# A change to a kernel

A Trainium2 kernel in raw Bass. Each change is traced through the code before it is run; then its result is given, and at the end why.

## The inputs

From the reference program:

~~~python
D_MODEL = 1024
BATCH = 1
SEQ = 512
DEPTH = 1
N_HEADS = 8
HEAD_DIM = 64
V_DIM = 2 * HEAD_DIM
QK_WIDTH = N_HEADS * 2 * HEAD_DIM
ATTN_WIDTH = N_HEADS * V_DIM
Q_BLOCK = 128
SSM_WIDTH = D_MODEL // 2
SSM_GROUP = 16
SSM_GROUPS = SSM_WIDTH // SSM_GROUP
SSM_STATE = 64
DT_MIN = 1e-3
DT_MAX = 1e-1
D_FF = 4 * D_MODEL
N_BUCKETS = 32
MAX_DISTANCE = 128
EPS = 1e-6
IN_WIDTH = 2 * QK_WIDTH + ATTN_WIDTH + SSM_WIDTH + 2 * D_MODEL
SPLITS = [QK_WIDTH, 2 * QK_WIDTH, 2 * QK_WIDTH + ATTN_WIDTH,
          2 * QK_WIDTH + ATTN_WIDTH + SSM_WIDTH,
          2 * QK_WIDTH + ATTN_WIDTH + SSM_WIDTH + D_MODEL]
kernel_name = 'hybrid_diffattn_s5_gated_block'
~~~

The reference program's inputs, by name, type and shape:

~~~text
x: float32 [1, 512, 1024]
g_mix: float32 [1, 1024]
w_in: float32 [1, 1024, 5632]
lambda_q1: float32 [1, 64]
lambda_k1: float32 [1, 64]
lambda_q2: float32 [1, 64]
lambda_k2: float32 [1, 64]
subln_g: float32 [1, 128]
rel_bias: float32 [32, 8]
ssm_a_re: float32 [1, 32, 64]
ssm_a_im: float32 [1, 32, 64]
ssm_log_dt: float32 [1, 32]
ssm_b_re: float32 [1, 32, 64, 16]
ssm_b_im: float32 [1, 32, 64, 16]
ssm_c_re: float32 [1, 32, 16, 64]
ssm_c_im: float32 [1, 32, 16, 64]
ssm_d: float32 [1, 512]
w_glu: float32 [1, 512, 2048]
w_out: float32 [1, 1024, 1024]
g_mlp: float32 [1, 1024]
w1: float32 [1, 1024, 4096]
w2: float32 [1, 4096, 1024]
g_final: float32 [1024]
~~~

## The kernel

This version passes the check below. Parts that the changes do not touch are left out, as marked.

~~~python
import math
from contextlib import ExitStack
import numpy as np
import concourse.bass as bass
from concourse import mybir
from concourse.alu_op_type import AluOpType as ALU
ACT = mybir.ActivationFunctionType
F32 = mybir.dt.float32
F32R = mybir.dt.float32r
P = 128
SEQ, D_MODEL = 512, 1024
N_HEADS, HEAD_DIM, V_DIM = 8, 64, 128
SSM_WIDTH, SSM_GROUP, SSM_GROUPS, SSM_STATE = 512, 16, 32, 64
# ... lines 14 to 18 left out
TOK = SEQ // P
KT = D_MODEL // P
UT = SSM_WIDTH // P
PAIRS = SSM_GROUPS // 2
CHUNK = 8
CHUNKS = SEQ // CHUNK
TAPS = 2 * CHUNK - 1
BIAS_W = 640
SKEW = 32
BLOCKS = N_HEADS * TOK
RING = 4
# ... lines 30 to 41 left out
def bucket_onehot():
    rel = SEQ - 1 - np.arange(BIAS_W)
# ... lines 44 to 49 left out
def build(nc, x, g_mix, w_in, lambda_q1, lambda_k1, lambda_q2, lambda_k2, subln_g, rel_bias,
# ... lines 51 to 54 left out
    at = {"next": base}
    def sb(name, shape, dt=F32, offset=None):
        size = 4 * int(np.prod(shape[1:]))
        if offset is None:
            offset = at["next"]
            at["next"] += (size + 31) // 32 * 32
        at[name] = offset
        return nc.alloc_sbuf_tensor_at(name, list(shape), dt, offset=offset)
    def sem(name):
        return ctx.enter_context(nc.semaphore(name))
    ident = sb("ident", [P, P])
    hT_hi = sb("hT_hi", [P, KT, SEQ], F32R)
    hT_lo = sb("hT_lo", [P, KT, SEQ], F32R)
    raw = sb("raw", [P, RING, 1024])
    w_hi = sb("w_hi", [P, RING, 1024], F32R)
    w_lo = sb("w_lo", [P, RING, 1024], F32R)
    mixA = sb("mixA", [P, TOK, D_MODEL])
    V = sb("V", [P, TOK, D_MODEL])
    u_sb = sb("u_sb", [P, TOK, SSM_WIDTH])
    u_nat = sb("u_nat", [P, CHUNK, PAIRS, SSM_GROUP])
    BT = sb("BT", [P, PAIRS, 2, P])
# ... lines 76 to 83 stand in the diff
    mag = sb("mag", [P, 5, PAIRS])
    powers = sb("powers", [P, CHUNK + 1, 2, PAIRS])
    pw = sb("pw", [P, 2, 2, PAIRS])
    pwt = sb("pwt", [P, 4, 4, PAIRS])
    mag8 = sb("mag8", [P, 3, PAIRS])
    eye16 = sb("eye16", [P, SSM_GROUP])
    cols = sb("cols", [P, 2 * KT + UT])
    gsub = sb("gsub", [P, V_DIM])
    ssq = sb("ssq", [P, TOK, N_HEADS])
    rsub = sb("rsub", [P, TOK, N_HEADS])
    ms = sb("ms", [P, 3, 2, TOK])
    rstd = sb("rstd", [P, 3, TOK])
    rstd2 = sb("rstd2", [P, TOK])
    mx = sb("mx", [P, 2, 2])
    nmx = sb("nmx", [P, 2, 2])
    sums = sb("sums", [P, 2, 2])
    rinv = sb("rinv", [P, 8, 2])
    cfac = sb("cfac", [P, 2, 1])
    nlam = sb("nlam", [P, 4])
    osq = sb("osq", [P, V_DIM])
# ... lines 104 to 110 stand in the diff
    c_pk = sb("c_pk", [P, 2, PAIRS, SSM_GROUP], offset=pt + 16384)
    oneh = sb("oneh", [N_BUCKETS, BIAS_W], offset=pt + 18432)
    frow = sb("frow", [N_HEADS, BIAS_W], offset=pt + 20992)
    cols_nat = sb("cols_nat", [2 * KT + UT, P], offset=pt + 23552)
    E_re = sb("E_re", [P, PAIRS, CHUNKS], offset=pt)
    E_im = sb("E_im", [P, PAIRS, CHUNKS], offset=pt + 4096)
    bbd = sb("bbd", [P, 2, PAIRS, 32], offset=pt + 8192)
    decay = sb("decay", [P, PAIRS, CHUNKS], offset=pt + 12288)
    lamv = sb("lamv", [P, 2, 2, HEAD_DIM], offset=at["BT"])
    rb = sb("rb", [N_BUCKETS, N_HEADS], offset=at["BT"] + 1024)
    dtt = sb("dtt", [PAIRS, 2, 2], offset=at["BT"] + 1088)
    BL = sb("BL", [P, PAIRS, 2, CHUNK, SSM_GROUP], offset=at["mixA"])
    bt = sb("bt", [P, 4, PAIRS, SSM_GROUP], offset=at["S"])
    Bb = sb("Bb", [P, 2, PAIRS, SSM_GROUP], offset=at["S"] + 4096)
# ... lines 125 to 130 stand in the diff
    y_rows = sb("y_rows", [P, TOK, PAIRS, 2, SSM_GROUP], offset=at["u_sb"])
    em = sb("em", [P, 2, PAIRS, CHUNKS // 2], offset=pt + 16384)
    rt = sb("rt", [P, 4, PAIRS * CHUNKS], offset=at["CL"])
    CLx = sb("CLx", [P, 2, PAIRS, CHUNK * SSM_GROUP], offset=at["u_sb"])
    Sx = sb("Sx", [P, 2, PAIRS, CHUNKS], offset=at["CL"] + 8192)
    y_sb = sb("y_sb", [P, CHUNK, PAIRS, SSM_GROUP], offset=at["CL"])
# ... lines 137 to 143 stand in the diff
    raw2 = sb("raw2", [P, RING, 1024], offset=at["u_sb"])
    T1_w = sb("T1_w", [P, 2, 1024], offset=at["UTc"])
    xg = sb("xg", [P, TOK, 512], offset=at["UTc"])
    fa_hi = sb("fa_hi", [P, 7, TILES, 256], F32R, offset=at["mixA"])
    fa_lo = sb("fa_lo", [P, 7, TILES, 256], F32R, offset=at["S"])
    fr = sb("fr", [P, 2, SEQ], offset=at["mixA"] + 28672)
    diag = sb("diag", [P, TOK, P], offset=at["mixA"] + 28672)
    ones = sb("ones", [P, P], offset=at["mixA"] + 28672 + 2048)
    fs = sb("fs", [P, 2, 2, SEQ], offset=at["CL"])
    gfin = sb("gfin", [P, D_MODEL], offset=at["CL"] + 8192)
    fsum = sb("fsum", [P, 4, 256], offset=at["CL"] + 12288)
    whole = sb("whole", [P, 2, SEQ], offset=at["CL"] + 12288)
    junk = sb("junk", [P, 512], offset=at["wT"])
    rows_rstd = sb("rows_rstd", [P, SEQ], offset=at["wT"] + 2048)
    ps = ctx.enter_context(nc.psum_tensor("ps", [P, 8, 512], F32))
    g1_col, g2_col, d_col = cols[:, 0:KT], cols[:, KT:2 * KT], cols[:, 2 * KT:2 * KT + UT]
    u_dram = nc.dram_tensor("u_dram", [SEQ, SSM_WIDTH], F32, kind="Internal").ap()
    y_dram = nc.dram_tensor("y_dram", [SEQ, SSM_WIDTH], F32, kind="Internal").ap()
    taps_dram = nc.dram_tensor("taps_dram", [SSM_WIDTH, TAPS * SSM_GROUP], F32, kind="Internal").ap()
    frow_dram = nc.dram_tensor("frow_dram", [N_HEADS, SKEW, BIAS_W], F32, kind="Internal").ap()
    x_in = [sem(f"x_in{t}") for t in range(TOK)]; cols_in = sem("cols_in"); x_again = sem("x_again")
    out_stored = sem("out_stored")
    raw2_in = [sem(f"raw2_in{i}") for i in range(RING)]
    diag_set = sem("diag_set"); rstd_spread = sem("rstd_spread"); rows_rstd_set = sem("rows_rstd_set")
    f_sum = sem("f_sum"); t1_in = sem("t1_in"); t1_sum = sem("t1_sum"); t2_sum = sem("t2_sum"); t3_sum = sem("t3_sum"); t4_sum = sem("t4_sum"); plus_done = sem("plus_done"); whole_set = sem("whole_set"); p1_joined = sem("p1_joined"); p6_joined = sem("p6_joined")
    c12_joined = sem("c12_joined"); p7_joined = sem("p7_joined"); c22_joined = sem("c22_joined"); c21_joined = sem("c21_joined")
    consts_in = sem("consts_in"); prm_in = sem("prm_in"); gfin_in = sem("gfin_in")
    frow_out = sem("frow_out"); frow_done = sem("frow_done"); frow_mm = sem("frow_mm")
    bias_in = [sem(f"bias_in{i}") for i in range(2)]
    raw_in = [sem(f"raw_in{i}") for i in range(RING)]
    w_hi_done = sem("w_hi_done"); w_lo_done = sem("w_lo_done"); unit_used = sem("unit_used")
    ident_set = sem("ident_set"); tiles_set = sem("tiles_set")
    x_squared = sem("x_squared"); x_sq = sem("x_sq"); ms_sum = sem("ms_sum")
    scale_ready = sem("scale_ready"); x_rt = sem("x_rt"); x_rstd = sem("x_rstd"); x_scaled = sem("x_scaled")
    turned = sem("turned"); hT_hi_done = sem("hT_hi_done"); hT_lo_done = sem("hT_lo_done")
    u_ready = sem("u_ready"); u_copied = sem("u_copied")
    nat_ready = sem("nat_ready"); nat_copied = sem("nat_copied"); nat_added = sem("nat_added")
    gates_done = sem("gates_done"); zt_used = sem("zt_used")
    cols_turned = sem("cols_turned"); cols_copied = sem("cols_copied")
    prep = sem("prep"); lam_dots = sem("lam_dots"); args_ready = sem("args_ready")
    prm_ready = sem("prm_ready"); prm_copied = sem("prm_copied"); prep_act = sem("prep_act")
    prm_turned = sem("prm_turned")
    bb_done = sem("bb_done"); bb_spread = sem("bb_spread"); spread_set = sem("spread_set"); c_turned = sem("c_turned"); c_packed = sem("c_packed")
    u_stored = sem("u_stored"); u_loaded = sem("u_loaded"); u_paired = sem("u_paired"); ut_turned = sem("ut_turned"); ut_copied = sem("ut_copied")
    BL_done = sem("BL_done"); bt_turned = sem("bt_turned"); bt_copied = sem("bt_copied"); CL_done = sem("CL_done")
    taps_mm = sem("taps_mm"); taps_set = sem("taps_set"); taps_stored = sem("taps_stored"); toep_in = sem("toep_in")
    drive_mm = sem("drive_mm"); drive_read = sem("drive_read"); states_done = sem("states_done")
    CL_kept = sem("CL_kept"); CL_crossed = sem("CL_crossed"); S_turned = sem("S_turned")
# ... lines 192 to 199 stand in the diff
    f_relu = sem("f_relu"); f_hi_done = sem("f_hi_done")
    f_sq = sem("f_sq"); f_lo_done = sem("f_lo_done"); out_ready = sem("out_ready"); gained = sem("gained")
    rows_gained = sem("rows_gained"); last_gained = sem("last_gained"); row2_ready = sem("row2_ready"); out_ready_hi = sem("out_ready_hi")
    block = ctx.enter_context(nc.Block())
    def col_unit(w, c0):
        return w[:, c0:c0 + P].rearrange("(k p) n -> p k n", p=P)
    def row_unit(w, r0, c0):
        return w[r0:r0 + 2 * P, c0:c0 + 512].rearrange("(k p) n -> p k n", p=P)
    def unit_source(u):
        if u < U_V:
            return row_unit(w_in, 256 * u, COL_U)
        if u < U_GA:
            return row_unit(w_in, 256 * ((u - U_V) % 4), COL_V + 512 * ((u - U_V) // 4))
        if u < U_QK:
            return row_unit(w_in, 256 * ((u - U_GA) % 4), COL_GA + 512 * ((u - U_GA) // 4))
        if u < U_GS:
# ... lines 216 to 227 left out
    def down_source(c, m):
        x, y = ((0, 0), (0, 1), (1, 1), (1, 0))[m // 2]
        r0 = 1024 * c + 512 * (m % 2)
        rows = w2[r0:r0 + 512, 512 * y:512 * y + 512].rearrange("(k x p) n -> x p k n", x=2, p=P)
        return rows[x]
# ... lines 233 to 257 left out
    def product_done(eng, c, j, t):
        if t == 0:
            eng.wait_ge(nat_ready, NATS + PRODUCTS * c + turn_of(c, j) + 1)
        else:
            eng.wait_ge(unit_used, product_unit(c, j, 1) + 1)
    def last_unit(c):
        if c < 2:
            return U_V + 4 * c + 3
        if c < 4:
            return U_GA + 4 * (c - 2) + 3
        if c < 6:
            return U_GS + 4 * (c - 4) + 3
        if c < 10:
            return U_GLU + 2 * (c - 6) + 1
        return U_OUT + 4 * (c - 10) + 3
    def qk_bank(v):
# ... lines 274 to 280 stand in the diff
        return ps[:, bank, c0:c0 + P * (i + 1)]
    def paired(n):
        return n < TOK * (N_HEADS - 1)
# ... lines 284 to 290 stand in the diff
        return (6, 7, 4, 5)[n]
    def turn_y_bank(k):
        return (5, 6, 7, 4)[k]
    def turn_bank(g, k):
        if g == 2 and k >= 4:
            return k - 4
        return (B_T + k) % 8 if g == 0 else B_T + k % 4
    def wait_rows(eng, c, t):
        if t < TOK - 1:
            eng.wait_ge(nat_ready, (TOK - 1) * c + t + 1)
        else:
            eng.wait_ge(unit_used, last_unit(c) + 1)
    @block.sync
    def _(sp):
        for t in range(TOK):
            sp.dma_start(mixA[:, t, :], x[0, P * t:P * t + P, :]).then_inc(x_in[t], 16)
        def load_raw(u):
            if u >= RING:
                sp.wait_ge(w_lo_done, u - RING + 1)
            dst = raw[:, u % RING, :]
            src = unit_source(u)
            sp.dma_start(dst.rearrange("p (k n) -> p k n", k=src.shape[1]), src).then_inc(raw_in[u % RING], 16)
        def load_bias(h):
            if h >= 2:
                sp.wait_ge(score_read, 2 * TOK * (h - 1))
# ... lines 316 to 318 left out
            for p0 in range(0, P, SKEW):
                src = bass.AP(frow_dram.tensor, h * SKEW * BIAS_W + P - 1 - p0, [[BIAS_W - 1, SKEW], [1, SEQ]])
                sp.dma_start(bias[p0:p0 + SKEW, h % 2, :], src).then_inc(bias_in[h % 2], 16)
        for u in range(RING):
            load_raw(u)
        for src, dst in ((ssm_log_dt[0].rearrange("(i two) -> i two", two=2), dtt[:, 0, :]),
                         (ssm_a_re[0].rearrange("(i two) s -> i (two s)", two=2), prm[:, 0, :]),
                         (ssm_a_im[0].rearrange("(i two) s -> i (two s)", two=2), prm[:, 1, :])):
            sp.dma_start(dst, src).then_inc(prm_in, 16)
        for src, dst in ((bass.AP(subln_g.tensor, 0, [[0, P], [1, V_DIM]]), gsub[:, :]),
                         (bass.AP(lambda_q1.tensor, 0, [[0, P], [1, HEAD_DIM]]), lamv[:, 0, 0, :]),
                         (bass.AP(lambda_k1.tensor, 0, [[0, P], [1, HEAD_DIM]]), lamv[:, 0, 1, :]),
                         (bass.AP(lambda_q2.tensor, 0, [[0, P], [1, HEAD_DIM]]), lamv[:, 1, 0, :]),
                         (bass.AP(lambda_k2.tensor, 0, [[0, P], [1, HEAD_DIM]]), lamv[:, 1, 1, :]),
# ... lines 333 to 339 left out
            sp.dma_start(dst, src).then_inc(consts_in, 16)
        def load_u():
            sp.wait_ge(u_stored, 16)
            for g2 in range(2):
                src = bass.AP(u_dram.tensor, 256 * g2, [[CHUNK * SSM_WIDTH, CHUNKS], [SSM_WIDTH, CHUNK], [1, 256]])
                dst = u_nat[64 * g2:64 * g2 + 64, :, :, :].rearrange("p t i h -> p t (i h)")
                sp.dma_start(dst, src).then_inc(u_loaded, 16)
        def store_taps():
            sp.wait_ge(taps_set, 2 * UT)
            sp.dma_start(taps_dram.rearrange("(b p) n -> p b n", p=P), taps[:, :, :]).then_inc(taps_stored, 16)
        def load_toep():
# ... lines 351 to 353 left out
            for t in range(CHUNK):
                src = bass.AP(taps_dram.tensor, SSM_GROUP * (CHUNK - 1 - t),
                              [[row, SSM_GROUP], [SSM_GROUP * row, SSM_GROUPS], [1, P]])
                sp.dma_start(toep[SSM_GROUP * t:SSM_GROUP * t + SSM_GROUP, :, :], src).then_inc(toep_in, 16)
# ... lines 358 to 361 left out
        def turn_states():
            sp.wait_ge(states_done, 2)
            for g2 in range(2):
                for ri in range(2):
                    sp.dma_start(Sx[64 * ri:64 * ri + 64, g2, :, :], S[64 * g2:64 * g2 + 64, ri, :, :]).then_inc(S_turned, 16)
        def move_y():
            sp.wait_ge(y_copied, UT)
            for g2 in range(2):
                dst = bass.AP(y_dram.tensor, 256 * g2, [[CHUNK * SSM_WIDTH, CHUNKS], [SSM_WIDTH, CHUNK], [1, 256]])
                src = y_sb[64 * g2:64 * g2 + 64, :, :, :].rearrange("p t i h -> p t (i h)")
                sp.dma_start(dst, src).then_inc(y_stored, 16)
# ... lines 373 to 375 left out
        for u in range(RING, U_MLP):
# ... lines 377 to 394 left out
            if U_QK + 6 <= u < U_QK + 6 + 2 * (N_HEADS - 2) and u % 2 == 0:
                load_bias((u - U_QK - 6) // 2 + 2)
            if u == U_OUT:
                sp.wait_ge(y_mm, UT)
# ... lines 399 to 401 left out
        def load_block(m, src):
            landed = raw_in[m] if m < RING else raw2_in[m - RING]
            sp.dma_start(raw_slot(m).rearrange("p (k n) -> p k n", k=src.shape[1]), src).then_inc(landed, 16)
        for c in range(CHUNKS_FF):
            for n in range(UPS):
                if c == 0 and n < RING:
                    sp.wait_ge(w_lo_done, U_MLP + n - RING + 1)
                elif c == 0:
                    sp.wait_ge(y_turned, UT)
# ... lines 411 to 439 left out
    def _(pool):
# ... lines 441 to 448 left out
        for u in range(U_V):
            pool.wait_ge(w_hi_done, u + 1)
            nc.gpsimd.tensor_tensor(w_lo[:, u % RING, :], raw[:, u % RING, :],
                                    w_hi[:, u % RING, :].bitcast(F32), ALU.subtract).then_inc(w_lo_done, 1)
# ... lines 453 to 494 left out
    def _(act):
        def col(src):
            return src.rearrange("(k p) -> k p", p=P)
        act.wait_ge(tiles_set, 2)
        nc.scalar.activation(osq[:, 0:1], eps_t[:, :], ACT.Sqrt)
        for src, dst in ((col(g_mix[0]), cols_nat[0:KT, :]), (col(g_mlp[0]), cols_nat[KT:2 * KT, :]),
                         (col(ssm_d[0]), cols_nat[2 * KT:, :])):
            act.dma_start(dst, src).then_inc(cols_in, 16)
# ... lines 503 to 510 left out
        nc.scalar.activation(cols[:, :], ps[:, turn_bank(0, KT - 1), 0:2 * KT + UT],
# ... lines 512 to 553 left out
        def copy_c():
            for ri in range(2):
                act.wait_ge(c_turned, ri + 1)
                for g2 in range(2):
                    rows = slice(64 * g2, 64 * g2 + 64)
                    src = ps[rows, 4 + ri, :].rearrange("p (t j g h) -> p (t j) g h", t=UT, g=2, h=SSM_GROUP)
                    nc.scalar.activation(c_pk[rows, ri, :, :], src[:, :, g2, :], ACT.Identity).then_inc(c_packed, 1)
        def copy_ut():
            for n in range(UT):
# ... lines 563 to 565 left out
        def keep_cl():
            act.wait_ge(CL_done, 2)
            for g2 in range(2):
                rows = slice(64 * g2, 64 * g2 + 64)
                nc.scalar.activation(CLx[rows, g2, :, :], CL[rows, g2, :, 1:CHUNK + 1, :].rearrange("p i t h -> p i (t h)"),
                                     ACT.Identity).then_inc(CL_kept, 1)
        def copy_bt(ri):
            for n in range(UT):
                act.wait_ge(bt_turned, UT * ri + n + 1)
# ... lines 575 to 577 left out
        for u in range(U_V, U_QK):
            split_hi(u + 2)
            c, last = (u - U_V) // 4, (u - U_V) % 4 == 3
            if u == U_V + 2:
                act.wait_ge(frow_out, 2)
                act.dma_start(frow_dram, frow[:, :].unsqueeze(1).to_broadcast([N_HEADS, SKEW, BIAS_W])).then_inc(frow_done, 16)
# ... lines 584 to 592 left out
            if last:
                for t in range(TOK):
                    wait_rows(act, c, t)
                    if c < 2:
                        nc.scalar.activation(V[:, t, 512 * c:512 * c + 512], ps[:, t, :],
                                             ACT.Identity).then_inc(nat_copied, 1)
                    else:
                        if c == 2:
                            act.wait_ge(bt_turned, 2 * UT)
                        nc.scalar.activation(mixA[:, t, 512 * (c - 2):512 * (c - 1)], ps[:, t, :], ACT.Tanh,
                                             scale=0.5).then_inc(nat_copied, 1)
        def copy_qk(v):
            act.wait_ge(unit_used, U_QK + v + 1)
            h = v // 2
            if h >= 2:
                act.wait_ge(score_ready, TOK * (h - 1))
# ... lines 609 to 615 stand in the diff
            L = P * (n % TOK + 1)
            act.wait_ge(nmax_ready, n + 1)
            for m in range(2):
                nc.scalar.activation(Pm[:, n % 2, m, 0:L], Pm[:, n % 2, m, 0:L], ACT.Exp,
                                     bias=nmx[:, n % 2, m:m + 1],
                                     accum_out=sums[:, n % 2, m:m + 1]).then_inc(exp_done, 1)
        def copy_wT(n):
            L = P * (n % TOK + 1)
            beside = paired(n) and n % TOK == 0
            act.wait_ge(wT_ready, n + (2 if beside else 1))
            if n >= 2:
                act.wait_ge(pv_done, n - 1)
            c0 = P if paired(n) and n % TOK == 1 else 0
            nc.scalar.activation(wT[:, n % 2, 0:L], ps[:, turned_bank(n), c0:c0 + L], ACT.Identity).then_inc(wT_copied, 1)
        def copy_y(b):
            act.wait_ge(y_mm, b + 1)
# ... lines 632 to 650 left out
        for a in range(0, BLOCKS, 2):
            h, i = a // TOK, a % TOK
            if i == 0 and 1 <= h <= UT:
# ... lines 654 to 660 left out
            if h < N_HEADS - 1:
# ... lines 662 to 682 left out
        square_o(N_HEADS - 1)
# ... lines 684 to 686 left out
        for u in range(U_GS + 4, U_GLU):
            split_hi(u + 2)
            if u == U_GS + 4:
                for k in range(UT):
# ... lines 691 to 693 left out
                for k in range(UT):
                    act.wait_ge(gelu_done, k + 1)
                    nc.scalar.activation(gT_hi[:, k, :], yg[:, k, :], ACT.Identity).then_inc(gT_hi_done, 1)
# ... lines 697 to 732 left out
        def step_hi(g, src):
            act.wait_ge(unit_used, U_MLP + g - RING + 1)
            nc.scalar.activation(w_hi[:, g % RING, :], src, ACT.Identity).then_inc(w_hi_done, 1)
# ... lines 736 to 751 left out
        def f_hi(c, n):
            q, b = n // 2, (n // 2) % 2
            act.wait_ge(f_sq, UPS * c + n + 1)
            if n % 2 == 0:
                out, src = fa_hi[:, A11, q, :], fs[:, b, 0, 0:256]
            else:
                out, src = fa_hi[:, A12:A22 + 1, q, :], fs[:, b, 1, :].rearrange("p (a t) -> p a t", a=2)
            nc.scalar.activation(out, src, ACT.Identity).then_inc(f_hi_done, 1)
# ... lines 760 to 833 left out
    def _(dve):
        steps = [0]
        def link(ins):
            steps[0] += 1
            ins.then_inc(prep, 1)
        def settle():
            dve.wait_ge(prep, steps[0])
        TT, TS, STT = nc.vector.tensor_tensor, nc.vector.tensor_scalar, nc.vector.scalar_tensor_tensor
        def turn_lo(g, k, gain):
            dve.wait_ge(hT_hi_done, KT * g + k + 1)
            src, hi = ps[:, turn_bank(g, k), :], hT_hi[:, k, :].bitcast(F32)
            if gain is None:
                ins = TT(hT_lo[:, k, :], src, hi, ALU.subtract)
            else:
                ins = STT(out=hT_lo[:, k, :], in0=src, scalar=gain[:, k:k + 1], in1=hi,
                          op0=ALU.mult, op1=ALU.subtract)
            ins.then_inc(hT_lo_done, 1)
# ... lines 851 to 861 left out
        def split_lo(n=1):
            for _ in range(n):
# ... lines 864 to 868 left out
                TT(w_lo[:, u % RING, :], raw[:, u % RING, :], w_hi[:, u % RING, :].bitcast(F32),
                   ALU.subtract).then_inc(w_lo_done, 1)
# ... lines 871 to 896 left out
        link(STT(out=prow(RED), in0=prow(TURNS), scalar=-C1, in1=prow(TH), op0=ALU.mult, op1=ALU.add))
        settle()
        link(STT(out=prow(RED), in0=prow(TURNS), scalar=-C2, in1=prow(RED), op0=ALU.mult, op1=ALU.add))
        settle()
        link(STT(out=prow(RED), in0=prow(TURNS), scalar=-C3, in1=prow(RED), op0=ALU.mult, op1=ALU.add))
# ... lines 902 to 904 left out
        STT(out=prow(ABS), in0=prow(RED), scalar=-1.0, in1=prow(RED), op0=ALU.mult,
# ... lines 906 to 927 left out
        link(TT(prow(CI), prow(T0), prow(T1), ALU.subtract))
# ... lines 929 to 938 left out
        TS(frow[:, 0:512], ps[0:N_HEADS, 5, :], 1.0, None, ALU.mult).then_inc(frow_out, 1)
        TS(frow[:, 512:BIAS_W], ps[0:N_HEADS, 6, 0:BIAS_W - 512], 0.0, MASKED, ALU.mult, ALU.add).then_inc(frow_out, 1)
        link(TT(nlam[:, 0:1], nlam[:, 3:4], nlam[:, 2:3], ALU.subtract))
# ... lines 942 to 952 left out
        TT(Bb[:, 0, :, :], bt[:, 0, :, :], bt[:, 1, :, :], ALU.subtract).then_inc(bb_done, 1)
        TT(Bb[:, 1, :, :], bt[:, 2, :, :], bt[:, 3, :, :], ALU.add).then_inc(bb_done, 1)
        def times(out_re, out_im, a_re, a_im, b_re, b_im, n):
# ... lines 956 to 961 left out
            link(TT(out_re, t[0], t[1], ALU.subtract))
# ... lines 963 to 986 left out
        TT(BL[:, :, 0, :, :], BL[:, :, 0, :, :], bl_t[:, 0, :, :, :], ALU.subtract).then_inc(BL_done, 1)
# ... lines 988 to 993 left out
        for ri in range(2):
            for g2 in range(2):
                rows, cols = slice(64 * g2, 64 * g2 + 64), slice(16 * g2, 16 * g2 + 16)
                TS(bbd[rows, ri, :, cols], Bb[rows, ri, :, :], 1.0, None, ALU.mult).then_inc(bb_spread, 1)
        split_lo()
        dve.wait_ge(c_packed, 4)
        dve.wait_ge(ut_turned, UT)
# ... lines 1001 to 1009 left out
        link(TT(CL[:, 0, :, :, :], CL[:, 0, :, :, :], cl_t[:, :, :, :], ALU.subtract))
# ... lines 1011 to 1015 left out
        STT(out=CL[:, 1, :, :, :], in0=CL[:, 1, :, :, :], scalar=-1.0, in1=cl_t[:, :, :, :],
            op0=ALU.mult, op1=ALU.subtract).then_inc(CL_done, 2)
# ... lines 1018 to 1022 left out
        for lv in range(3):
            link(TT(pwt[:, 0, 0, :], s_re, s_re, ALU.mult))
            link(TT(pwt[:, 1, 0, :], s_im, s_im, ALU.mult))
            link(STT(out=pw[:, lv % 2, 1, :], in0=s_re, scalar=2.0, in1=s_im, op0=ALU.mult, op1=ALU.mult))
            settle()
            link(TT(pw[:, lv % 2, 0, :], pwt[:, 0, 0, :], pwt[:, 1, 0, :], ALU.subtract))
# ... lines 1029 to 1040 left out
        for lv in range(levels):
# ... lines 1042 to 1051 left out
            link(STT(out=q_im, in0=p_re, scalar=2.0, in1=p_im, op0=ALU.mult, op1=ALU.mult))
            settle()
            link(TT(E_re[:, :, n:2 * n], a, b, ALU.subtract))
            link(TT(q_re, pwt[:, 0, 0, :], pwt[:, 1, 0, :], ALU.subtract))
# ... lines 1056 to 1065 left out
        TS(taps[:, :, own:], ps[:, B_S, :].rearrange("p (b n) -> p b n", b=UT), 1.0, None, ALU.mult).then_inc(taps_set, UT)
        dve.wait_ge(taps_set, UT)
        for b in range(UT):
            at0 = taps[:, b, own:own + SSM_GROUP]
            STT(out=at0, in0=eye16[:, :], scalar=d_col[:, b:b + 1], in1=at0, op0=ALU.mult,
# ... lines 1071 to 1080 left out
        for k, (src, e) in enumerate(((in_re, er), (in_im, ei), (in_im, er), (in_re, ei))):
            TT(t[k], src, e, ALU.mult).then_inc(drive_read, 1)
# ... lines 1083 to 1085 left out
        link(TT(t[2], t[2], t[3], ALU.subtract))
# ... lines 1087 to 1091 left out
        settle()
        link(TT(t[0], t[1], er, ALU.mult))
        link(TT(t[2], t[3], ei, ALU.mult))
        dve.wait_ge(taps_stored, 16)
        link(nc.vector.memset(S[:, :, :, 0:1], 0.0))
        settle()
        link(TT(t[1], t[1], ei, ALU.mult))
        link(TT(t[3], t[3], er, ALU.mult))
        def chunks(ap):
            return ap.rearrange("p (i c) -> p i c", c=CHUNKS)[:, :, 0:CHUNKS - 1]
        TT(S[:, 0, :, 1:], chunks(t[0]), chunks(t[2]), ALU.subtract).then_inc(states_done, 1)
        settle()
        TT(S[:, 1, :, 1:], chunks(t[1]), chunks(t[3]), ALU.add).then_inc(states_done, 1)
        def gate_a(c):
            for t in range(TOK):
                dve.wait_ge(nat_copied, TOK * (2 + c) + t + 1)
# ... lines 1108 to 1117 stand in the diff
            dve.wait_ge(score_ready, scores_needed(n))
            dve.wait_ge(bias_in[h % 2], 16 * (P // SKEW) * (h // 2 + 1))
            if n >= 2:
                dve.wait_ge(wT_ready, n - 1)
            for m in range(2):
                nc.vector.tensor_tensor_reduce(
                    out=Pm[:, n % 2, m, 0:L], in0=score_place(n, m),
                    in1=bias[:, h % 2, SEQ - L:SEQ], scale=1.0, scalar=-3e38,
                    op0=ALU.add, op1=ALU.max, accum_out=mx[:, n % 2, m:m + 1]).then_inc(score_read, 1)
            dve.wait_ge(score_read, 2 * n + 2)
            TS(nmx[:, n % 2, :], mx[:, n % 2, :], -1.0, None, ALU.mult).then_inc(nmax_ready, 1)
        def post(n):
            L = P * (n % TOK + 1)
            dve.wait_ge(exp_done, 2 * n + 2)
            nc.vector.reciprocal(rinv[:, n % 8, :], sums[:, n % 2, :]).then_inc(att_step, 1)
            dve.wait_ge(att_step, 3 * n + 1)
            STT(out=cfac[:, n % 2, :], in0=rinv[:, n % 8, 1:2], scalar=sums[:, n % 2, 0:1], in1=nlam[:, 0:1],
                op0=ALU.mult, op1=ALU.mult).then_inc(att_step, 1)
            dve.wait_ge(att_step, 3 * n + 2)
            STT(out=Pm[:, n % 2, 0, 0:L], in0=Pm[:, n % 2, 1, 0:L], scalar=cfac[:, n % 2, :],
# ... lines 1138 to 1161 stand in the diff
                split_lo_to(U_GS + 4)
            if a == BLOCKS - 2:
                split_lo_to(U_GS + 6)
        gate_o(N_HEADS - 1)
        def gate_s(c):
            for t in range(TOK):
                dve.wait_ge(nat_copied, TOK * (4 + c) + t + 1)
                g = mixS[:, t, 512 * c:512 * c + 512]
                TS(g, g, 0.25, 0.25, ALU.mult, ALU.add).then_inc(gates_done, 1)
        gate_s(0)
        split_lo_to(U_GS + 7)
        for k in range(UT):
            dve.wait_ge(gT_hi_done, k + 1)
            TT(gT_lo[:, k, :], yg[:, k, :], gT_hi[:, k, :].bitcast(F32), ALU.subtract).then_inc(gT_lo_done, 1)
        split_lo_to(U_GLU + 2)
        gate_s(1)
        for half in range(2):
            cols = slice(512 * half, 512 * half + 512)
            split_lo_to(U_GLU + 4 * half + 3)
            for t in range(TOK):
                n = TOK * half + t
                dve.wait_ge(nat_copied, TOK * (6 + half) + t + 1)
                dve.wait_ge(gates_done, 4 * TOK)
                STT(out=mixS[:, t, cols], in0=zt[:, n % 2, :], scalar=1.0, in1=mixS[:, t, cols],
# ... lines 1186 to 1201 left out
            for t in range(TOK):
                dve.wait_ge(nat_added, TOK * half + t + 1)
                for h in range(4 * half, 4 * half + 4):
                    hc = slice(V_DIM * h, V_DIM * h + V_DIM)
                    STT(out=mixA[:, t, hc], in0=mixA[:, t, hc], scalar=rsub[:, t, h:h + 1], in1=mixS[:, t, hc],
# ... lines 1207 to 1226 left out
        def step_lo(g, src):
            dve.wait_ge(w_hi_done, U_MLP + g + 1)
            TT(w_lo[:, g % RING, :], src, w_hi[:, g % RING, :].bitcast(F32), ALU.subtract).then_inc(w_lo_done, 1)
# ... lines 1230 to 1234 left out
        def relu_f(c, n):
            dve.wait_ge(unit_used, up_unit(c, n) + 1)
            dve.wait_ge(f_sq, max(0, UPS * c + n - 1))
            STT(out=fr[:, n % 2, :], in0=ps[:, up_bank(c, n), :], scalar=0.0, in1=rows_rstd[:, :],
                op0=ALU.max, op1=ALU.mult).then_inc(f_relu, 1)
        def f_lo(c, n):
            q, b = n // 2, (n // 2) % 2
            if n % 2 == 0:
                op, src = slice(A11, A11 + 1), fs[:, b, 0:1, 0:256]
            else:
                op, src = slice(A12, A22 + 1), fs[:, b, 1, :].rearrange("p (a t) -> p a t", a=2)
            dve.wait_ge(f_hi_done, 3 * (TILES * c + q) + n % 2 + 1)
            TT(fa_lo[:, op, q, :], src, fa_hi[:, op, q, :].bitcast(F32), ALU.subtract).then_inc(f_lo_done, 1)
        def sums_f(c, q):
# ... lines 1249 to 1253 left out
            TT(s1, a22, a21, ALU.subtract).then_inc(f_sum, 1)
            TT(s3, a11, a21, ALU.subtract).then_inc(f_sum, 1)
            dve.wait_ge(f_sum, done + 1)
            STT(out=s2, in0=s1, scalar=-1.0, in1=a11, op0=ALU.mult, op1=ALU.subtract).then_inc(f_sum, 1)
            dve.wait_ge(f_sum, done + 3)
            TT(s4, a12, s2, ALU.add).then_inc(f_sum, 1)
        def sums_lo(c, q):
            dve.wait_ge(f_hi_done, 3 * (TILES * c + q) + 3)
            TT(fa_lo[:, S1:S4 + 1, q, :], fsum[:, :, :], fa_hi[:, S1:S4 + 1, q, :].bitcast(F32),
               ALU.subtract).then_inc(f_lo_done, 1)
        def plus(c, j, t, row, side, before):
# ... lines 1265 to 1267 left out
            TT(x2[:, row, cols], x2[:, row, cols], ps[:, product_bank(c, j, t), :],
               ALU.subtract if j == 3 else ALU.add).then_inc(plus_done, 1)
# ... lines 1270 to 1291 left out
        def join_p6():
# ... lines 1293 to 1296 left out
            for t in range(2):
                dve.wait_ge(p6_joined, t + 1)
                dve.wait_ge(plus_done, PLUS * (LAST_FF - 1) + 7 + t)
                TT(x2[:, t, 512:1024], x2[:, t, 512:1024], whole[:, t, :], ALU.subtract).then_inc(c12_joined, 1)
        def join_p7():
# ... lines 1302 to 1305 left out
            for t in range(2):
                dve.wait_ge(p7_joined, t + 1)
                dve.wait_ge(plus_done, PLUS * (LAST_FF - 1) + 4 + 2 * t)
                TT(x2[:, 2 + t, 512:1024], x2[:, 2 + t, 512:1024], whole[:, t, :], ALU.subtract).then_inc(c22_joined, 1)
# ... lines 1310 to 1313 left out
        def finish_row(t):
            row_rstd(t)
            cols = half_cols(t, 1)
            STT(out=x2[:, t, cols], in0=x2[:, t, cols], scalar=rstd[:, 2, t:t + 1], in1=gfin[:, cols],
# ... lines 1318 to 1404 left out
    def _(pe):
        def mm3(dst, a_hi, a_lo, b_hi, b_lo, start, stop):
            nc.tensor.matmul(dst, a_hi, b_hi, start=start, stop=False)
            nc.tensor.matmul(dst, a_hi, b_lo, start=False, stop=False)
            return nc.tensor.matmul(dst, a_lo, b_hi, start=False, stop=stop)
# ... lines 1410 to 1415 left out
        def row_unit_mm(u, c, r, n_rows, hi, lo, ready, per_row, tiles=range(TOK)):
# ... lines 1417 to 1423 left out
                    if t == 0 and ready is not None:
                        pe.wait_ge(ready, per_row + k + 1)
                    wc = slice(512 * k2, 512 * k2 + 512)
                    tc_ = slice(P * t, P * t + P)
                    mm = mm3(ps[:, t, :], hi[:, k, tc_], lo[:, k, tc_], w_hi[:, u % RING, wc],
                             w_lo[:, u % RING, wc], r == 0 and k2 == 0, r == n_rows - 1 and k2 == 1)
                if r == n_rows - 1 and t < TOK - 1:
                    mm.then_inc(nat_ready, 1)
            if TOK - 1 in tiles:
                unit_done(mm)
        def unit_done(mm):
            mm.then_inc(unit_used, 1)
        COPIED = {0: 0, 1: 1, 2: 2, 3: 3, 4: 4, 5: 5, 6: 6, 8: 7}
        ADDED = {7: 0, 9: 1, 10: 2, 11: 3}
        def nat_free(c, t):
            if c == 0:
# ... lines 1440 to 1446 stand in the diff
                else:
                    pe.wait_ge(nat_copied, TOK * c + t - 1)
            elif c == 5:
                if t < B_WT:
                    pe.wait_ge(score_read, 2 * BLOCKS)
                elif t == B_WT:
                    pe.wait_ge(wT_copied, BLOCKS)
                else:
                    pe.wait_ge(o_gated, BLOCKS)
            elif c - 1 in COPIED:
                pe.wait_ge(nat_copied, TOK * COPIED[c - 1] + t + 1)
            else:
                pe.wait_ge(nat_added, TOK * ADDED[c - 1] + t + 1)
        def turn(g, ks, src, ready, count):
            pe.wait_ge(ready, count)
            for k in ks:
                if k >= 4:
                    pe.wait_ge(hT_lo_done, KT * g + k - 3)
                elif g == 1:
                    pe.wait_ge(qk_copied, 2 * N_HEADS)
                    pe.wait_ge(nat_copied, 5 * TOK)
                    pe.wait_ge(gelu_done, UT)
                elif g == 2:
                    pe.wait_ge(hT_lo_done, 2 * KT)
                for t in range(TOK):
                    mm = nc.tensor.transpose(ps[:, turn_bank(g, k), P * t:P * t + P], src[:, t, P * k:P * k + P],
# ... lines 1473 to 1478 left out
        for t in range(TOK):
# ... lines 1480 to 1484 left out
            if t == 0:
                pe.wait_ge(cols_in, 16 * N_COLS)
                nc.tensor.transpose(ps[:, turn_bank(0, KT - 1), 0:2 * KT + UT], cols_nat[:, :],
                                    ident[0:2 * KT + UT, 0:2 * KT + UT]).then_inc(cols_turned, 1)
# ... lines 1489 to 1492 left out
        for u in range(U_SSM, U_V):
            pe.wait_ge(w_lo_done, u + 1)
            for t in range(TOK):
# ... lines 1496 to 1505 left out
                elif u == U_V - 1:
# ... lines 1507 to 1514 left out
        def bias_row():
            pe.wait_ge(consts_in, 16 * N_CONST)
            pe.wait_ge(u_copied, 3)
            nc.tensor.matmul(ps[0:N_HEADS, 5, :], rb[:, :], oneh[:, 0:512], start=True, stop=True)
            nc.tensor.matmul(ps[0:N_HEADS, 6, 0:BIAS_W - 512], rb[:, :], oneh[:, 512:BIAS_W], start=True,
                             stop=True).then_inc(frow_mm, 1)
        def turn_c():
            for ri in range(2):
# ... lines 1523 to 1526 left out
                for ut in range(UT):
# ... lines 1528 to 1530 left out
        def turn_u():
            pe.wait_ge(u_paired, 1)
            for n in range(UT):
                if n == 0:
                    pe.wait_ge(frow_out, 2)
                elif n == 1:
# ... lines 1537 to 1543 left out
        def turn_bl(ri):
            pe.wait_ge(BL_done, ri + 1)
            for n in range(UT):
                if ri:
                    pe.wait_ge(bt_copied, n + 1)
                else:
                    pe.wait_ge(ut_copied, UT)
# ... lines 1551 to 1554 left out
        def kernel_taps():
            pe.wait_ge(bb_spread, 4)
            pe.wait_ge(CL_done, 2)
            pe.wait_ge(bt_copied, UT + 1)
# ... lines 1559 to 1565 left out
        def drive():
            pe.wait_ge(bt_copied, 2 * UT)
# ... lines 1568 to 1576 left out
        def readouts(b):
            if b == 0:
                pe.wait_ge(S_turned, 64)
# ... lines 1580 to 1582 left out
            pe.wait_ge(score_read, 2 * TOK * (b + 1))
# ... lines 1584 to 1593 left out
        def turn_y():
            pe.wait_ge(y_ordered, TOK)
            pe.wait_ge(y_copied, UT)
            for k in range(UT):
                if turn_y_bank(k) in (B_QK, B_GATE):
                    pe.wait_ge(nat_copied, 5 * TOK)
                else:
                    pe.wait_ge(score_read, 2 * BLOCKS)
                for t in range(TOK):
                    rows = y_rows[:, t, 4 * k:4 * k + 4, :, :].rearrange("p i g h -> p (i g h)")
                    mm = nc.tensor.transpose(ps[:, turn_y_bank(k), P * t:P * t + P], rows, ident[:, :])
# ... lines 1605 to 1610 left out
            if u == U_V + 1:
                turn_c()
            if u == U_V + 3:
                turn_u()
            if u == U_BT:
                turn_bl(0)
            if u == U_BT + 1:
                turn_bl(1)
            if u == U_TAPS:
                kernel_taps()
            if u == U_DRIVE:
                drive()
        def qk_part(v, ks):
            u = U_QK + v
            if ks[0] == 0:
                pe.wait_ge(w_lo_done, u + 1)
# ... lines 1627 to 1636 stand in the diff
                    pe.wait_ge(drive_read, 4)
            mm = col_mm(u, qk_bank(v), ks)
            if ks[-1] == KT - 1:
                unit_done(mm)
# ... lines 1641 to 1669 stand in the diff
            for j in range(i + 1):
                mm = nc.tensor.transpose(ps[:, turned_bank(n), c0 + P * j:c0 + P * j + P], Pm[:, n % 2, 0, P * j:P * j + P],
                                         ident[:, :])
            mm.then_inc(wT_ready, 1)
        def pv(n):
            h, i = n // TOK, n % TOK
            pe.wait_ge(wT_copied, n + 1)
            if i == 0 and h:
                pe.wait_ge(o_gated, TOK * h)
            for j in range(i + 1):
                mm = nc.tensor.matmul(ps[:, B_O, P * i:P * i + P], wT[:, n % 2, P * j:P * j + P],
                                      V[:, j, V_DIM * h:V_DIM * h + V_DIM], start=(j == 0), stop=(j == i))
            mm.then_inc(pv_done, 1)
        def gate_tile(t):
            nat_free(4, t)
            for r in range(4):
# ... lines 1686 to 1696 left out
        for h in range(N_HEADS - 1):
# ... lines 1698 to 1712 left out
            if h < UT:
                readouts(h)
        for n in range(TOK * (N_HEADS - 1), BLOCKS):
            if n % TOK == 0:
                scores(N_HEADS - 1)
# ... lines 1718 to 1729 left out
        for u in range(U_GLU, U_OUT):
            n = u - U_GLU
            row_unit_mm(u, 6 + n // 2, n % 2, 2, gT_hi, gT_lo, gT_lo_done, 0)
# ... lines 1733 to 1749 left out
        def up(c, n):
# ... lines 1751 to 1754 left out
            elif c == 0:
                pe.wait_ge(f_relu, (0, 0, 0, 0, 1, 2, 5, 6)[n])
            elif n < 2:
# ... lines 1758 to 1769 left out
        def product(c, j):
# ... lines 1771 to 1773 left out
            for t in range(2):
                bank, rows = product_bank(c, j, t), slice(P * t, P * t + P)
                if c == 0 and j in (0, 2, 4):
                    if j == 0:
                        pe.wait_ge(f_relu, 3 + t)
                    elif j == 2:
# ... lines 1780 to 1784 left out
                elif j == 3:
                    pe.wait_ge(plus_done, PLUS * c + 1 + t)
                elif j == 5 and c < LAST_FF:
                    pe.wait_ge(plus_done, PLUS * c + 4 + 2 * t)
                elif j == 5:
                    pe.wait_ge(p1_joined, t + 1)
                    pe.wait_ge(whole_set, t + 1)
                elif j == 6 and c < LAST_FF:
                    pe.wait_ge(plus_done, PLUS * c + 7 + t)
                elif j == 6:
                    pe.wait_ge(p6_joined, t + 1)
                for i in range(2):
# ... lines 1797 to 1799 left out
                    for k2 in range(2):
# ... lines 1801 to 1805 left out
                        mm = mm3(ps[:, bank, :], fa_hi[:, op, q, rows], fa_lo[:, op, q, rows],
# ... lines 1807 to 1822 left out
def kernel(**inputs):
# ... lines 1824 to 1833 left out
    out = nc.dram_tensor("out", (1, SEQ, D_MODEL), F32, kind="ExternalOutput").ap()
# ... lines 1835 to 1837 left out
~~~

## The check

Each version is built for the chip and then run in the instruction-level simulator with its race detector on. The run must end, and the outputs must be finite and agree with the reference within bounds. A version can fail by a data race, a semaphore race, a deadlock, NaN or inf, wrong values, a read of memory that it has not written, or a refusal by the build. The simulator fills memory that was never written with NaN and refuses most reads of bytes that still belong to an earlier tile.

## Change 1, to the kernel above

~~~diff
--- before.py
+++ after.py
@@ -76,8 +76,8 @@
     UTc = sb("UTc", [P, PAIRS, P])
     CL = sb("CL", [P, 2, PAIRS, CHUNK + 1, SSM_GROUP])
     S = sb("S", [P, 2, PAIRS, CHUNKS])
-    qT = sb("qT", [P, 2, SEQ])
-    kT = sb("kT", [P, 2, SEQ])
+    q_hi = sb("q_hi", [P, 2, SEQ], F32R)
+    k_hi = sb("k_hi", [P, 2, SEQ], F32R)
     bias = sb("bias", [P, 2, SEQ])
     Pm = sb("Pm", [P, 2, 2, SEQ])
     wT = sb("wT", [P, 2, SEQ])
@@ -104,7 +104,7 @@
     eps_t = sb("eps_t", [P, 1])
     halfpi = sb("halfpi", [P, 1])
     assert at["next"] <= nc.sbuf_usable_end, (at["next"], nc.sbuf_usable_end)
-    pt = at["qT"]
+    pt = at["q_hi"]
     prm = sb("prm", [PAIRS, 20, P], offset=pt)
     b_nat = sb("b_nat", [P, 2, PAIRS, SSM_GROUP], offset=pt + 10240)
     c_nat = sb("c_nat", [P, 2, UT, 2, SSM_STATE], offset=pt + 12288)
@@ -125,6 +125,8 @@
     turned_powers = sb("turned_powers", [P, CHUNK, 2, PAIRS], offset=at["S"] + 6144)
     bl_t = sb("bl_t", [P, 2, PAIRS, CHUNK, SSM_GROUP], offset=at["CL"])
     cl_t = sb("cl_t", [P, PAIRS, CHUNK + 1, SSM_GROUP], offset=at["u_sb"])
+    q_lo = sb("q_lo", [P, 2, SEQ], F32R, offset=at["S"])
+    k_lo = sb("k_lo", [P, 2, SEQ], F32R, offset=at["S"] + 4096)
     taps = sb("taps", [P, UT, TAPS * SSM_GROUP], offset=at["S"])
     toep = sb("toep", [P, SSM_GROUPS, P], offset=at["BT"])
     u_pairs = sb("u_pairs", [P, PAIRS, CHUNK, SSM_GROUP], offset=at["u_sb"])
@@ -137,7 +139,7 @@
     y_nat = sb("y_nat", [P, TOK, SSM_WIDTH], offset=at["u_nat"])
     yg = sb("yg", [P, UT, SEQ], offset=at["CL"])
     mixS = sb("mixS", [P, TOK, D_MODEL], offset=at["V"])
-    gT_hi = sb("gT_hi", [P, UT, SEQ], F32R, offset=at["qT"])
+    gT_hi = sb("gT_hi", [P, UT, SEQ], F32R, offset=at["q_hi"])
     gT_lo = sb("gT_lo", [P, UT, SEQ], F32R, offset=at["bias"])
     zt = sb("zt", [P, 2, SEQ], offset=at["Pm"] + 4096)
     x2 = sb("x2", [P, TOK, D_MODEL], offset=at["BT"])
@@ -192,8 +194,8 @@
     y_mm = sem("y_mm"); y_copied = sem("y_copied"); y_stored = sem("y_stored"); y_loaded = sem("y_loaded"); y_ordered = sem("y_ordered")
     y_turned = sem("y_turned"); gelu_done = sem("gelu_done")
     gT_hi_done = sem("gT_hi_done"); gT_lo_done = sem("gT_lo_done")
-    qk_copied = sem("qk_copied")
-    score_ready = sem("score_ready"); first_map = sem("first_map"); score_read = sem("score_read"); nmax_ready = sem("nmax_ready")
+    qk_copied = sem("qk_copied"); qk_lo_done = sem("qk_lo_done")
+    score_ready = sem("score_ready"); score_read = sem("score_read"); nmax_ready = sem("nmax_ready")
     exp_done = sem("exp_done"); att_step = sem("att_step"); wT_ready = sem("wT_ready")
     wT_copied = sem("wT_copied"); pv_done = sem("pv_done"); o_squared = sem("o_squared")
     o_gated = sem("o_gated"); rsub_step = sem("rsub_step"); mixed_done = sem("mixed_done")
@@ -274,7 +276,11 @@
         if v == 1:
             return B_SCORE
         return (B_QK, B_GATE)[v % 2]
-    SCORE_ORDER = ((1, 0), (2, 1), (2, 0), (1, 1), (0, 0), (0, 1), (3, 0), (3, 1))
+    HI_HI, LO_HI, HI_LO = range(3)
+    SCORE_ORDER = ((2, 0, 0), (2, 1, 0), (2, 0, 1), (2, 1, 1), (2, 0, 2), (2, 1, 2),
+                   (1, 0, 0), (0, 1, 0), (0, 1, 1), (1, 0, 1), (0, 1, 2), (1, 0, 2),
+                   (3, 1, 0), (0, 0, 0), (0, 0, 1), (3, 1, 1), (0, 0, 2), (3, 0, 0), (3, 1, 2),
+                   (3, 0, 1), (1, 1, 0), (1, 1, 1), (3, 0, 2), (1, 1, 2))
     def score_place(n, m):
         i = n % TOK
         bank, c0 = ((B_SCORE + m, 0), (5, 256 * m), (B_SCORE + m, P), (6 + m, 0))[i]
@@ -284,7 +290,7 @@
     def turned_bank(n):
         return B_QK if paired(n) and n % TOK == TOK - 1 else B_WT
     def scores_needed(n):
-        return TOK * (n // TOK) + (3, 1, 3, 4)[n % TOK]
+        return TOK * (n // TOK) + (1, 4, 4, 4)[n % TOK]
     def gate_bank(c, t):
         return (B_QK, B_GATE)[t % 2] if c == 4 else t
     def ut_bank(n):
@@ -609,7 +615,7 @@
             if v == 0:
                 act.wait_ge(states_done, 2)
                 act.wait_ge(frow_done, 16)
-            dst = (qT, kT)[v % 2][:, h % 2, :]
+            dst = (q_hi, k_hi)[v % 2][:, h % 2, :]
             nc.scalar.activation(dst, ps[:, qk_bank(v), :], ACT.Identity,
                                  scale=(HEAD_DIM ** -0.5 if v % 2 == 0 else 1.0)).then_inc(qk_copied, 1)
         def exps(n):
@@ -1108,10 +1114,22 @@
                 g = mixA[:, t, 512 * c:512 * c + 512].rearrange("p (h v) -> p h v", v=V_DIM)
                 STT(out=g, in0=g, scalar=1.0, in1=gsub[:, :].unsqueeze(1).to_broadcast([P, 4, V_DIM]),
                     op0=ALU.add, op1=ALU.mult).then_inc(gates_done, 1)
+        def lo_qk(v):
+            dve.wait_ge(qk_copied, v + 1)
+            if v == 0:
+                dve.wait_ge(S_turned, 64)
+            h, src = v // 2, ps[:, qk_bank(v), :]
+            if v % 2 == 0:
+                ins = STT(out=q_lo[:, h % 2, :], in0=src, scalar=HEAD_DIM ** -0.5, in1=q_hi[:, h % 2, :].bitcast(F32),
+                          op0=ALU.mult, op1=ALU.subtract)
+            else:
+                ins = TT(k_lo[:, h % 2, :], src, k_hi[:, h % 2, :].bitcast(F32), ALU.subtract)
+            ins.then_inc(qk_lo_done, 1)
         split_lo_to(U_QK + 2)
         gate_a(0)
         split_lo_to(U_QK + 3)
-        gate_a(1)
+        lo_qk(0)
+        lo_qk(1)
         def pre(n):
             h, i = n // TOK, n % TOK
             L = P * (i + 1)
@@ -1138,24 +1156,29 @@
                 in1=Pm[:, n % 2, 0, 0:L], op0=ALU.mult, op1=ALU.add).then_inc(att_step, 1)
         def gate_o(h):
             dve.wait_ge(o_squared, TOK * (h + 1))
+            dve.wait_ge(gates_done, TOK if h < N_HEADS // 2 else 2 * TOK)
             for i in range(TOK):
                 n = TOK * h + i
                 g = mixA[:, i, V_DIM * h:V_DIM * h + V_DIM]
                 STT(out=g, in0=ps[:, B_O, P * i:P * i + P], scalar=rinv[:, n % 8, 0:1], in1=g,
                     op0=ALU.mult, op1=ALU.mult).then_inc(o_gated, 1)
-        dve.wait_ge(gates_done, 2 * TOK)
         for a in range(0, BLOCKS, 2):
             h, i = a // TOK, a % TOK
             pre(a)
             pre(a + 1)
             post(a)
+            if i and h < N_HEADS - 1:
+                lo_qk(2 * h + 2)
             post(a + 1)
+            if i and h < N_HEADS - 1:
+                lo_qk(2 * h + 3)
             if i == 0 and h >= 1:
                 gate_o(h - 1)
             if a == 0:
                 split_lo_to(U_QK + 4)
             elif a == 2:
                 split_lo_to(U_QK + 6)
+                gate_a(1)
             elif h < N_HEADS - 1 and i == 0:
                 split_lo_to(U_QK + 2 * (h + 1) + 4)
             if a == BLOCKS - 6:
@@ -1440,7 +1463,7 @@
                 pe.wait_ge(hT_lo_done, KT)
             elif c == 4:
                 if t == 0:
-                    pe.wait_ge(qk_copied, 2 * N_HEADS)
+                    pe.wait_ge(qk_lo_done, 2 * N_HEADS)
                     pe.wait_ge(wT_copied, TOK * (N_HEADS - 1))
                 elif t == 1:
                     pe.wait_ge(score_read, 2 * (BLOCKS - 2))
@@ -1627,10 +1650,10 @@
                 if v == 1:
                     pe.wait_ge(nat_copied, 3 * TOK + 1)
                 elif v % 2:
-                    pe.wait_ge(qk_copied, v - 1)
+                    pe.wait_ge(qk_lo_done, v - 1)
                     pe.wait_ge(score_read, 2 * TOK * (v // 2 - 1) + 4)
                 elif v:
-                    pe.wait_ge(qk_copied, v - 1)
+                    pe.wait_ge(qk_lo_done, v - 1)
                     if v >= 4:
                         pe.wait_ge(wT_copied, TOK * (v // 2 - 1))
                 else:
@@ -1641,29 +1664,31 @@
         for v in range(2):
             qk_part(v, range(KT))
         def scores(h):
-            pe.wait_ge(qk_copied, 2 * h + 2)
             if h == 0:
                 pe.wait_ge(nat_copied, 4 * TOK)
+                pe.wait_ge(qk_lo_done, 2)
             else:
+                pe.wait_ge(qk_copied, 2 * h + 2)
                 pe.wait_ge(score_read, 2 * TOK * h)
-            for i, m in SCORE_ORDER:
-                L = P * (i + 1)
-                if (i, m) == (1, 1):
-                    pe.wait_ge(first_map, h + 1)
-                if (i, m) == (TOK - 1, 0) and 1 <= h <= UT:
+            for i, m, part in SCORE_ORDER:
+                if (i, m, part) == (2, 0, LO_HI):
+                    pe.wait_ge(qk_lo_done, 2 * h + 1)
+                if (i, m, part) == (2, 0, HI_LO):
+                    pe.wait_ge(qk_lo_done, 2 * h + 2)
+                if (i, m, part) == (TOK - 1, 1, HI_HI) and 1 <= h <= UT:
                     pe.wait_ge(y_copied, h)
                 rows = slice(HEAD_DIM * m, HEAD_DIM * m + HEAD_DIM)
-                mm = nc.tensor.matmul(score_place(TOK * h + i, m), qT[rows, h % 2, P * i:P * i + P],
-                                      kT[rows, h % 2, 0:L], start=True, stop=True)
-                if (i, m) == (1, 0):
-                    mm.then_inc(first_map, 1)
-                elif m == 1 and i != 2:
-                    mm.then_inc(score_ready, 2 if i == 0 else 1)
+                q, k = (q_lo if part == LO_HI else q_hi), (k_lo if part == HI_LO else k_hi)
+                mm = nc.tensor.matmul(score_place(TOK * h + i, m), q[rows, h % 2, P * i:P * i + P],
+                                      k[rows, h % 2, 0:P * (i + 1)], start=(part == HI_HI), stop=(part == HI_LO))
+                if (i, m, part) == (0, 0, HI_LO):
+                    mm.then_inc(score_ready, 1)
+            mm.then_inc(score_ready, 3)
         def turn_w(n):
             pe.wait_ge(att_step, 3 * n + 3)
             i = n % TOK
             if paired(n) and i == TOK - 1:
-                pe.wait_ge(qk_copied, 2 * (n // TOK) + 3)
+                pe.wait_ge(qk_lo_done, 2 * (n // TOK) + 3)
             elif n and not (paired(n) and i == 1):
                 pe.wait_ge(wT_copied, n)
             c0 = P if paired(n) and i == 1 else 0
~~~

### Trace

1. Hunks in order.
- `qT`, `kT` become F32R `q_hi`, `k_hi`, same shape; `pt` and `gT_hi` follow the rename.
- New `q_lo`, `k_lo` [P, 2, 512] F32R at `at["S"]` and `at["S"] + 4096`.
- `qk_lo_done` added, `first_map` removed.
- `SCORE_ORDER` now 24 triples (i, m, part); `scores_needed` (1, 4, 4, 4).
- `copy_qk` writes the hi tensors.
- VectorE: new `lo_qk` reads `qk_bank(v)`; `gate_a(1)` moves to a == 2; the `gates_done` wait moves into `gate_o`.
- TensorE: waits in `nat_free(4, 0)`, `qk_part`, `turn_w` move from `qk_copied` to `qk_lo_done`; `scores` does three matmuls per place.

2. Space and aliasing. `S` is 2·16·64·4 = 8192 bytes; `q_lo` and `k_lo` are 4096 bytes each and fill it exactly. Do they overwrite live states? `lo_qk(0)` waits `S_turned >= 64`, all four DMAs of `turn_states`, which follow `states_done >= 2`; `taps` was released by `taps_stored` before the memset of `S`. `readouts` waits on `S_turned`, which points to `Sx`; its operand lines are left out. The writer of slot h % 2 is `lo_qk(2h)`/`lo_qk(2h+1)`, and the readers wait `qk_lo_done` 2h+1 and 2h+2 (h = 0: 2 up front). Reuse: `lo_qk(4)` waits `qk_copied >= 5`, and `copy_qk(4)` waits `score_ready >= 4`, raised by the last matmul of head 0. The Trainium skill (TensorE: Matmul & The Clock Gate) states that matmuls complete in program order, so slot 0 is free.

3. `score_ready` counts: 1 at (0,0,2), 3 at the last matmul: 4 per head, as before. Block 0 needs (0,1,*) and (0,0,*); (0,1,2) is position 11, (0,0,2) position 17. Blocks 1 to 3 need 4. The counts match.

4. Banks per place. `ps[:, B_S, :]`-style constants are left out, but `score_place` gives: i=0 bank B_SCORE+m cols 0:128; i=1 bank 5 cols 256m; i=2 bank B_SCORE+m cols 128:512; i=3 bank 6+m. `nat_free(5, t)` waits `score_read` for t < B_WT, consistent with B_SCORE = 0 and banks 0, 1. After position 17, while `pre(0)` reads B_SCORE and B_SCORE+1, TensorE writes (3,0,0) bank 6, (3,1,2) bank 7, bank 6, bank 5, 5, 6, 5. No overlap with the reader.

5. Do interleaved groups clear each other's written bits? The Trainium skill (PSUM — Partial Sum Buffer) states that a start matmul clears the bits of its whole bank on the quadrants it writes, here all 128 partitions, so no other group there may be open. Bank B_SCORE: (2,0) positions 1, 3, 5; (0,0) starts at 14. Bank B_SCORE+1: (2,1) 2, 4, 6; (0,1) 8, 9, 11. Bank 5: (1,0) 7, 10, 12; (1,1) starts at 21. Bank 6: (3,0) 18, 20, 23. Bank 7: (3,1) 13, 16, 19. Each group is closed before the next start in its bank.

6. Row tiles. m=0 uses partitions 0:64, m=1 uses 64:128, so they are different row tiles, and the same PSUM page warns that these must not write one bank together. Only bank 5 takes both: (1,0,2) at position 12 and (1,1,0) at 21. The removed `first_map` wait ordered exactly this pair. What orders it now? Between them come (0,0,0), (0,0,1), (0,0,2), (3,0,0), (3,0,1), five matmuls on the m=0 rows. Each needs the tile that (1,0,2) held, so on the chip (1,0,2) has left it before 21 starts. No semaphore lies between them: the `y_copied` wait at position 13 is about ScalarE and exists only for 1 <= h <= 4. The order appears arranged so that same-tile matmuls separate the two writes. Whether the detector counts a later same-tile matmul as ordering, the Trainium skill does not say. This stays the open risk.

7. Bank 6 and `y_copied`. The wait stood before (3,0), bank 6; it now stands before (3,1,0), bank 7, at position 13, ahead of both banks 6 and 7. Bank 5 is written before the wait in both orders. Nothing is lost.

8. `lo_qk` against other users of `qk_bank`. ScalarE's read ends at `qk_copied >= v+1`, which `lo_qk` waits for, so the two engines do not read together. Next TensorE writes: v=2 (B_QK) waits `qk_lo_done >= 1`, releasing v=0. v=1 uses B_SCORE; `scores(0)` waits `qk_lo_done >= 2`. v=3 (B_GATE) waits 2; v=5 waits 4, releasing v=3; v=15 waits 14, releasing v=13. `turn_w` with i=3 writes B_QK after `qk_lo_done >= 2h+3`, that is `lo_qk(2h+2)`. If B_GATE is bank 5, as `score_read >= 8(v//2-1)+4` and the old order suggest, does (1,0,0) of head h hit `lo_qk(2h+1)`? The wait `qk_lo_done >= 2h+2` sits at position 5, before position 7. Positions 1 to 4 write only B_SCORE banks. `nat_free(4, 0)` waits for 16, the total: 2 + 7·2.

9. Deadlock? At a = 4h+2 VectorE runs `pre`, `pre`, `post(4h+2)`, `lo_qk(2h+2)`, `post(4h+3)`, `lo_qk(2h+3)`. `turn_w(4h+3)` needs `att_step` from `post(4h+3)` and `lo_qk(2h+2)`, both earlier on VectorE. `lo_qk(2h+3)` needs `copy_qk(2h+3)`, hence `qk_part(2h+3)`, which waits `qk_lo_done >= 2h+2` (previous head) and `score_read >= 8h+4` (after `pre(4h+1)`), plus `w_lo_done`. For h=0, unit U_QK+3 is split at a == 0 through `split_lo_to(U_QK + 4)`; for h=1, `U_QK + 6` at a == 2; for h=2, at a = 4, `U_QK + 8`. `turn_w(4h+3)` already waited `qk_copied >= 2h+3`, so `qk_part(2h+2)` precedes it. Whether `qk_part(2h+3)` and its copy precede later dependants is in the TensorE and ScalarE loops, which are left out. If `qk_part(2h+3)` follows `turn_w(4h+3)`, that turn needs only `lo_qk(2h+2)`, so no cycle forms there. `lo_qk(1)` before the loop needs `copy_qk(1)`, with unit U_QK+1 split earlier.

10. `gate_a(1)` and `gates_done`. It now issues at a == 2, before `gate_o(0)` at a = 4. `gate_o(h<4)` touches columns below 512 and waits 4; h >= 4 waits 8, reached at a == 2. Both are waits on VectorE's own earlier increments. `gate_s` still brings the count to 16.

11. Operands and values. Hi tensors are written by ScalarE as F32R, lo by VectorE as F32R with hi read through `bitcast(F32)`; each instruction has one PSUM input, and those for q have the immediate scalar 0.125. Matmul pairs are both F32R, K=64, N at most 512. The sum hi·hi + lo·hi + hi·lo drops only lo·lo, with the scale applied identically to hi and lo.

12. Weighing. Counts, accumulation groups, slot reuse and bank handovers close on printed waits. No fault is certain. The riskiest access is (1,1,0) into bank 5 after (1,0,2) from the other row tile, without `first_map`; `SCORE_ORDER`, with five m=0 matmuls between, closes it. A flagged bank conflict there is possible, a deadlock in the unprinted loops less so. The forecast is a pass.

Verdict before the run: it passes the check (chance of passing: 62 in 100).

### Result

The version failed with a data race.

~~~text
PsumBankConflict: PSUM bank conflict (core 0): PE WRITE(ps) and the earlier PE WRITE(ps) both use PSUM bank 5, partitions 0-31, and nothing orders them: the earlier instruction is PE instruction #738 and engine PE is only synchronized with PE instructions through #720. PSUM collision: two Tensor Engine matmuls from different row tiles (stationary operands at SBUF partitions 0 and 64, tiling mode 64x128) write the same PSUM bank quadrant (partitions 0-127 and 0-127) without ordering. The PE array runs different row tiles of one tiling mode concurrently; on trn2 this is NRT error 1004 (PSUM_COLLISION) at 4 or more fp32 columns per matmul and silently wrong sums at 1-2 columns.
Prior Instruction I-4496 :  PE Matmult out=[dt.float32@ps_set+2560:[[4096, 128], [1, 256]]] in=[dt.float32r@k_lo_111_set:[[1024, 64], [1, 256]], dt.float32r@q_hi_63_set+128:[[1024, 64], [1, 128]]] start_tensor_calc=False stop_tensor_calc=True tile_size=(64, 128) tile_position=(0, 0) 
Current Instruction I-4505 :  PE Matmult out=[dt.float32@ps_set+2816:[[4096, 128], [1, 256]]] in=[dt.float32r@k_hi_64_set+65536:[[1024, 64], [1, 256]], dt.float32r@q_hi_63_set+65664:[[1024, 64], [1, 128]]] start_tensor_calc=True stop_tensor_calc=False tile_size=(64, 128) tile_position=(64, 0) 
~~~

## Trying a fix

Step 6 left this open. The prior write, #738 at ps+2560, is `(1, 0, HI_LO)`; the current one at ps+2816 is `(1, 1, HI_HI)`, both in bank 5. TensorE is synchronized only through #720, so the removed `first_map` handshake must return.

~~~diff
--- before.py
+++ after.py
@@ -196,5 +196,5 @@
     gT_hi_done = sem("gT_hi_done"); gT_lo_done = sem("gT_lo_done")
     qk_copied = sem("qk_copied"); qk_lo_done = sem("qk_lo_done")
-    score_ready = sem("score_ready"); score_read = sem("score_read"); nmax_ready = sem("nmax_ready")
+    score_ready = sem("score_ready"); first_map = sem("first_map"); score_read = sem("score_read"); nmax_ready = sem("nmax_ready")
     exp_done = sem("exp_done"); att_step = sem("att_step"); wT_ready = sem("wT_ready")
     wT_copied = sem("wT_copied"); pv_done = sem("pv_done"); o_squared = sem("o_squared")
@@ -1676,4 +1676,6 @@
                 if (i, m, part) == (2, 0, HI_LO):
                     pe.wait_ge(qk_lo_done, 2 * h + 2)
+                if (i, m, part) == (1, 1, HI_HI):
+                    pe.wait_ge(first_map, h + 1)
                 if (i, m, part) == (TOK - 1, 1, HI_HI) and 1 <= h <= UT:
                     pe.wait_ge(y_copied, h)
@@ -1682,4 +1684,6 @@
                 mm = nc.tensor.matmul(score_place(TOK * h + i, m), q[rows, h % 2, P * i:P * i + P],
                                       k[rows, h % 2, 0:P * (i + 1)], start=(part == HI_HI), stop=(part == HI_LO))
+                if (i, m, part) == (1, 0, HI_LO):
+                    mm.then_inc(first_map, 1)
                 if (i, m, part) == (0, 0, HI_LO):
                     mm.then_inc(score_ready, 1)
~~~

The last m=0 write to bank 5 raises `first_map` once per head, and the first m=1 write there waits for `h + 1`, nine places later in `SCORE_ORDER`, so the wait cannot deadlock. Every other score bank takes one row tile per head, and the next head waits on `score_read`. One semaphore returns and no memory is added. The remaining risk is a second fault hidden behind this one, likely in the handovers of `lo_qk` to loops left out. Chance of passing: 80 in 100.

The patched version passed the check.

The passing run bears out the cause: with the `first_map` increment and wait back, no conflict is reported and no second fault appears; the patched version was not run on a chip. The patch cures the fault by real completion order. It keeps the three-part scores and gives up only the freedom of (1,1), and of the matmuls queued behind it, to start before (1,0) completes. The printed `score_place` shows no other score bank with both row tiles; the value of `B_SCORE` is in the lines left out.

## Why change 1 failed

The Trainium skill (PSUM — Partial Sum Buffer) leaves it to software to synchronize different row tiles that write one bank. Before the change, `pe.wait_ge(first_map, h + 1)` did so; afterwards only queue order was left.

On a chip such a collision gives error 1004, but whether these two can overlap with five matmuls of the same row tile between them is not settled by the printed code (not run).

The trace in hindsight. Step 6 found the pair and noted that "No semaphore lies between them", but argued from five m=0 matmuls that "on the chip (1,0,2) has left it before 21 starts". That was assumed: program order of starts and completions does not by itself show that the earlier write has finished when a matmul on the other row tile starts. Step 12 turned the open risk into a closure: "`SCORE_ORDER`, with five m=0 matmuls between, closes it". An issue order is not a wait. The claim in step 12 that "bank handovers close on printed waits" was false for the two row tiles in bank 5, where the diff had taken the wait out.

The diff showed the removed wait and increment, and the PSUM page cited in step 6 puts this synchronization on software. The passing kernel kept that wait although two matmuls, (2,1) and (2,0), already stood between (1,0) and (1,1), one of them on the m=0 rows, so spacing had not been relied on. The counts of step 3 and the positions of step 5 hold on recount.

To carry over. When matmuls of one tiling mode take their stationary operands from different row tiles (such as partitions 0 and 64), list the PSUM banks and quadrants that both write. Require that the later one waits, directly or through another engine, for a count that is reached only once the earlier one has completed, or that an explicit drain of TensorE stands between them. Matmuls issued in between are not that order.
